# A change to a kernel

A Trainium2 kernel in raw Bass. Each change is traced through the code before it is run; then its result is given, and at the end why.

## The inputs

From the reference program:

~~~python
D_MODEL = 1024
BATCH = 1
SEQ = 512
DEPTH = 2
POOL_GROUPS = 4
POOL_GROUP_DIM = 64
POOL_WINDOWS = (2, 4, 8, 16)
D_POOL = POOL_GROUPS * POOL_GROUP_DIM
D_CONV = 256
CONV_WIDTH = 31
N_HEADS = 8
N_KV_HEADS = 2
HEAD_DIM = 64
D_ATTN = N_HEADS * HEAD_DIM
D_KV = N_KV_HEADS * HEAD_DIM
IDX_HEADS = 8
IDX_DIM = 64
TOPK_MAX = 256
Q_BLOCK = 128
ROPE_THETA = 10000.0
N_BRANCH = 3
IN_SIZES = (D_POOL, 2 * D_CONV, D_ATTN, D_KV, D_KV, IDX_HEADS * IDX_DIM, IDX_DIM, IDX_HEADS, N_BRANCH * D_MODEL)
D_IN = sum(IN_SIZES)
D_FF = 2816
FFN_CONV_WIDTH = 3
LN_EPS = 1e-5
DEEPNORM_ALPHA = (2 * DEPTH) ** 0.25
DEEPNORM_BETA = (8 * DEPTH) ** -0.25
GRID_W = 64
CTX_LEN = 256
N_EVEN = (DEPTH + 1) // 2
N_ODD = DEPTH // 2
EPS = 1e-6
RWKV_HEAD = 64
RWKV_HEADS = (3 * D_MODEL // 4) // RWKV_HEAD
RWKV_W = RWKV_HEADS * RWKV_HEAD
LORA_W = 64
LORA_A = 64
FOUR_GROUPS = 4
FOUR_W = D_MODEL - RWKV_W
FOUR_GROUP_W = FOUR_W // FOUR_GROUPS
MIX_W = RWKV_W + FOUR_W
RWKV_GN_EPS = 64e-5
def setup_inputs(seed=0):
    out = dict(first_inputs(seed))
    for name, value in second_inputs(seed + 1).items():
        if name != "x":
            out[name + "_2"] = value
    return out
def setup_inputs(seed=0):
    import zlib
    import numpy as np
    out = dict(_drawn_inputs(seed))
    spreads = {}
    factors = {'b_in': 4.073,
     'conv_dw_b': 5.036,
     'conv_ln_g': 8.0,
     'conv_ln_b': 8.0,
     'ffn_dw_b': 4.527,
     'ev_w2_2': 5.599,
     'ev_lnx_b_2': 4.477}
    for name, (base, spread) in spreads.items():
        noise = np.random.default_rng([zlib.crc32(name.encode()), seed]).standard_normal(out[name].shape)
        drawn = base * np.exp(spread * noise) if base else spread * noise
        out[name] = __import__('jax').numpy.asarray(drawn.astype(out[name].dtype))
    for name, factor in factors.items():
        out[name] = (out[name] * factor).astype(out[name].dtype)
    return out
~~~

## The kernel

This version passes the check below. Parts that the changes do not touch are left out, as marked.

~~~python
import math
from contextlib import ExitStack, contextmanager
import numpy as np
import concourse.bass as bass
from concourse import mybir
F32 = mybir.dt.float32
F32R = mybir.dt.float32r
I32 = mybir.dt.int32
ALU = mybir.AluOpType
ACT = mybir.ActivationFunctionType
AX_X = mybir.AxisListType.X
P = 128
D = 1024
KD = D // P
L = 512
# ... lines 16 to 19 left out
TAPS = 31
HEADS, HEAD_DIM = 8, 64
TOPK = min(256, L // 4)
QB = L // P
# ... lines 24 to 30 left out
RW_HEADS = 12
# ... lines 32 to 34 left out
CH = 64
NCH = T2 // CH
RET_HEADS = 8
DECAY = math.exp(-0.5)
C_POOL, C_CONV, C_Q, C_K, C_V, C_QI, C_KI, C_WI, C_GATE = 0, 256, 768, 1280, 1408, 1536, 2048, 2112, 2120
PICKED = -3.0e38
FUTURE = -2.0e38
MASKED = -1.0e30
# ... lines 43 to 74 left out
    cut = np.zeros((P, 2, POOL_TAIL))
# ... lines 76 to 136 left out
    sems, held, turn = [], None, 0
# ... lines 138 to 141 left out
def stage(nc, names, ahead=None):
    ctx = ExitStack()
    Used.turn = 1 - Used.turn
    sems = []
    if ahead:
        sems += ahead.sems
        ctx.push(ahead.held)
    sems += [ctx.enter_context(nc.semaphore(f"{n}_{Used.turn}")) for n in names.split()]
    with nc.Block() as block:
        if Used.sems:
            @block.gpsimd
            def _(pool):
                clear(pool, Used.sems)
        yield block, sems
    if Used.held:
        Used.held.close()
    Used.sems, Used.held = sems, ctx
# ... lines 159 to 164 left out
    Used.sems, Used.held = [], None
class Chain:
    def __init__(self, engine, sem):
        self.engine, self.sem, self.count = engine, sem, 0
    def then(self, instruction):
        self.count += 1
        instruction.then_inc(self.sem, 1)
        self.engine.wait_ge(self.sem, self.count)
# ... lines 173 to 181 left out
        done = 0
# ... lines 183 to 217 left out
def layer_norm(nc, x, sq, stats, psum, mean_w, gain, bias, eps, silu=False, parts=None):
# ... lines 219 to 300 left out
class NormEnd:
    NAMES = "norm_scaled norm_shifted norm_rounded rest_dve rest_pool "
    COUNT = 5
    def __init__(self, nc, sems, x, stats, gain, bias, parts):
        self.nc, self.x, self.stats, self.gain, self.bias, self.parts = nc, x, stats, gain, bias, parts
        self.scaled, self.shifted, self.rounded, self.rest_dve, self.rest_pool = sems
    def act(self, act):
        S, x = self.nc.scalar, self.x
# ... lines 309 to 331 left out
    def __init__(self, nc, ctx, name, landing, width, split=2):
        sb = lambda what, n, dt: ctx.enter_context(nc.sbuf_tensor(f"{name}_{what}", [P, n, width], dt))
        self.landing, self.split = landing, split
        self.raw = sb("raw", landing, F32)[:, :, :]
        self.hi, self.lo = [], []
        if split:
            hi, lo = sb("hi", split, F32R), sb("lo", split, F32R)
            self.hi = [hi[:, i, :] for i in range(split)]
            self.lo = [lo[:, i, :] for i in range(split)]
class Ahead:
    turn = 0
    def __init__(self, nc, ring, loads, split=0):
        Ahead.turn = (Ahead.turn + 1) % 3
        self.nc, self.ring, self.loads, self.split = nc, ring, loads, split
        self.held = ExitStack()
        self.sems = [self.held.enter_context(nc.semaphore(f"ahead{Ahead.turn}_landed{i}")) for i in range(ring.landing)]
    def send(self, sp, i):
        for place, view in self.loads[i]:
            sp.dma_start(place(self.ring.raw[:, i, :]), view).then_inc(self.sems[i], 16)
    def width(self, i):
        return sum(math.prod(view.shape[1:]) for _, view in self.loads[i])
    def hi(self, act, i):
        act.wait_ge(self.sems[i], 16 * len(self.loads[i]))
        return self.nc.scalar.activation(self.ring.hi[i][:, 0:self.width(i)], self.ring.raw[:, i, 0:self.width(i)], ACT.Identity)
    def lo(self, i):
        n = self.width(i)
        return self.nc.vector.tensor_tensor(self.ring.lo[i][:, 0:n], self.ring.raw[:, i, 0:n],
                                            self.ring.hi[i][:, 0:n].bitcast(F32), ALU.subtract)
class Products:
    def __init__(self, nc, sems, ring, loads, groups, psum, regions, raw_tiles=(), both=(), ahead=None, pieces=1, need=None):
        self.nc, self.ring, self.loads, self.groups = nc, ring, loads, groups
        n = ring.landing
        self.landed = sems[:n]
        self.hi_done, self.first_lo_done, self.lo_done, self.ready, self.by_act, self.by_dve = sems[n:n + 6]
        self.more = sems[n + 6:]
        self.psum, self.regions, self.need = psum, regions, need
        count, self.lands = [0] * n, []
        for i, parts in enumerate(loads):
            count[i % n] += 16 * len(parts)
            self.lands.append(count[i % n])
        self.width = [sum(math.prod(view.shape[1:]) for _, view in parts) for parts in loads]
        self.last_of = {g[0]: i for i, g in enumerate(groups)}
        self.split_tiles = [t for t in range(len(loads)) if t not in raw_tiles]
        self.split_at = {t: i for i, t in enumerate(self.split_tiles)}
        self.whole = set(raw_tiles) | set(both)
        self.first = min(ring.split, len(self.split_tiles))
        self.sent, self.made = (n, ahead.split) if ahead else (0, 0)
# ... lines 379 to 382 left out
    def names(ring, ahead=None):
        landed = "" if ahead else " ".join(f"weights_landed{i}" for i in range(ring.landing))
        return landed + " hi_done first_lo_done lo_done products_ready evacuated_act evacuated_dve "
    def region(self, g):
        at, width = self.regions[self.region_at[g] % len(self.regions)]
        return self.psum[:, at:at + width]
    def evacuated(self, g, who):
        return sum(x[2] == who for x in self.groups[:g + 1])
# ... lines 391 to 395 left out
    def load(self, sp, start=0, stop=None):
# ... lines 397 to 402 left out
    def send_next(self, sp, ahead):
        n, tiles = self.ring.landing, len(self.loads)
        for i in range(n):
            self.place_free(sp, max(t for t in range(tiles) if t % n == i))
            ahead.send(sp, i)
    def split_hi(self, act, i):
        if i >= len(self.split_tiles) or i < self.made:
            return
        t, n = self.split_tiles[i], self.ring.split
        act.wait_ge(self.landed[t % self.ring.landing], self.lands[t])
        if i >= n:
            act.wait_ge(self.ready, self.last_of[self.split_tiles[i - n]] + 1)
        width, pieces = self.width[t], self.pieces if i == 0 else 1
        for j in range(pieces):
            a, b = width * j // pieces, width * (j + 1) // pieces
            self.nc.scalar.activation(self.ring.hi[i % n][:, a:b], self.ring.raw[:, t % self.ring.landing, a:b], ACT.Identity)\
                .then_inc(self.hi_done, 1)
    def split_before(self, act, g):
        tile = self.groups[g][0]
        if g == 0:
            for i in range(self.ring.split):
                self.split_hi(act, i)
        elif self.groups[g - 1][0] != tile and tile in self.split_at and self.split_at[tile]:
            self.split_hi(act, self.split_at[tile] + self.ring.split - 1)
    def count(self, i):
        return i + 1 - self.made + (self.pieces - 1)
    def wait_lo(self, engine, i):
        if i < self.made:
            return
        if i < self.first:
            engine.wait_ge(self.first_lo_done, self.count(i))
        else:
            engine.wait_ge(self.lo_done, i - self.first + 1)
    def make_lo(self, engine, ops, i, done):
        t, pieces = self.split_tiles[i], self.pieces if i == 0 else 1
        n, width = self.ring.split, self.width[t]
        for j in range(pieces):
            a, b = width * j // pieces, width * (j + 1) // pieces
            engine.wait_ge(self.hi_done, self.count(i) - pieces + j + 1)
            ops.tensor_tensor(self.ring.lo[i % n][:, a:b], self.ring.raw[:, t % self.ring.landing, a:b],
                              self.ring.hi[i % n][:, a:b].bitcast(F32), ALU.subtract).then_inc(done, 1)
    def split_first(self, dve):
        for i in range(self.made, self.first):
            self.make_lo(dve, self.nc.vector, i, self.first_lo_done)
# ... lines 447 to 449 left out
    def multiply(self, pe, g):
        tile, products, who = self.groups[g]
        by_piece = g == 0 and self.pieces > 1
        if g == 0 or self.groups[g - 1][0] != tile:
            if tile in self.whole:
                pe.wait_ge(self.landed[tile % self.ring.landing], self.lands[tile])
            if tile in self.split_at and not by_piece:
                self.wait_lo(pe, self.split_at[tile])
        prior = self.region_at[g] - len(self.regions)
        if prior >= 0 and (g == 0 or self.groups[g - 1][2]):
            before = self.groups[self.finals[prior]][2]
            pe.wait_ge(self.by_act if before == "act" else self.by_dve, self.evacuated(self.finals[prior], before))
        raw = self.ring.raw[:, tile % self.ring.landing, :]
        hi = lo = None
# ... lines 464 to 476 stand in the diff
        return view if width is None else view[:, :, left:left + width]
    return place
def ffn(nc, ring, loads, groups, n_up, thirds, psum, u, cv, hidden, h, col, ahead, norm_of):
    with stage(nc, Products.names(ring, ahead) + NormEnd.NAMES + "step convolved activated multiplied rounded parted", ahead) as (block, sems):
        def need(pe, g, i):
            if i % 3 == 0:
                if g == 0:
                    norm.wait(pe, i // 3)
                elif n_up <= g < n_up + len(thirds):
                    pe.wait_ge(parted, thirds[g - n_up][0] + i // 3 + 1)
        s = Products(nc, sems, ring, loads, groups, psum, [(512 * b, 512) for b in range(8)], ahead=ahead, need=need)
        norm = norm_of(s.more[:NormEnd.COUNT])
        step, convolved, activated, multiplied, rounded, parted = s.more[NormEnd.COUNT:]
# ... lines 490 to 560 left out
def between(nc, pool_in, pool_w, pw, pool_y, conv, o, sq, stats, psum, mean_w, col, parts, ahead):
# ... lines 562 to 565 left out
    V, S = nc.vector, nc.scalar
# ... lines 567 to 639 left out
def merge_and_out(nc, ring, loads, groups, n_merge, psum, gates, early, y3, merged, wo_parts, h, ahead, next_tiles):
    with stage(nc, Products.names(ring, ahead) + "step opened merged rounded rested", ahead) as (block, sems):
# ... lines 642 to 645 left out
        step, opened, merged_, rounded, rested = s.more
# ... lines 647 to 678 left out
        def _(dve):
# ... lines 680 to 684 left out
            for m in range(KD):
                dve.wait_ge(opened, opened_by[m])
                for j in range(3):
                    g = 3 * m + j
                    dve.wait_ge(s.ready, g + 1)
                    nc.vector.tensor_tensor(y3[:, j, :], s.region(g), gates[:, j * KD + m, :], ALU.mult).then_inc(s.by_dve, 1)
                dve.wait_ge(s.by_dve, 3 * m + 3)
                chain.then(nc.vector.tensor_tensor(y3[:, 0, :], y3[:, 0, :], y3[:, 1, :], ALU.add))
                nc.vector.tensor_tensor(merged[:, m, :], y3[:, 0, :], y3[:, 2, :], ALU.add).then_inc(merged_, 1)
                dve.wait_ge(merged_, m + 1)
                if m:
                    rest(m - 1)
            rest(KD - 1)
            for m in range(KD):
# ... lines 699 to 730 stand in the diff
            @block.gpsimd
            def _(pool):
# ... lines 733 to 888 stand in the diff
        s = Products(nc, sems, ring, loads, groups, psum, regions, raw_tiles, both)
        @block.sync
        def _(sp):
            s.load(sp)
        @block.gpsimd
# ... lines 894 to 902 left out
        def _(act):
            for g, group in enumerate(groups):
                s.split_before(act, g)
                if group[2] == "act":
                    act.wait_ge(s.ready, g + 1)
                    evacuate(g, s.region(g)).then_inc(s.by_act, 1)
# ... lines 909 to 919 left out
def dense(nc, offset, n_k, moving, step=256, columns=None, start=True, stop=True):
    def product(k, i, which, part):
        def issue(raw, hi, lo, region):
            at = offset + k * step
            to = region[:, columns[0]:columns[1]] if columns else region
            return nc.tensor.matmul(to, (hi, lo)[which][:, at:at + P], moving(k)[part],
                                    start=start and k == 0 and i == 0, stop=stop and k == n_k - 1 and i == 2)
        return issue
    return [product(k, i, which, part) for k in range(n_k) for i, (which, part) in enumerate(((0, 0), (0, 1), (1, 0)))]
def moving_of(parts):
    return lambda k: (parts[0][:, k, :], parts[1][:, k, :])
# ... lines 931 to 942 left out
def transpose_in(nc, x_tokens, h, psum, ident, x_dram):
    with stage(nc, "x_landed turned taken") as (block, sems):
        x_landed, turned, taken = sems
# ... lines 946 to 968 left out
        positions_landed, step, reduced, cos_arg, made, stored = sems
# ... lines 970 to 997 left out
def first_block_layer(nc, l, w, h, parts, common, psum, rope_dram, columns):
    ident, mean_d, rot64 = common["ident"], common["mean_d"], common["rot64"]
    w_in = layer(w["w_in"], l).rearrange("(k p) n -> p k n", p=P)
# ... lines 1001 to 1028 left out
    col = lambda name, i=0: cols(columns, at[name] + i)
    whole = ExitStack()
    ring = Ring(nc, whole, "weights", 2, KD * P)
    with ExitStack() as ctx:
        sb = lambda name, shape: ctx.enter_context(nc.sbuf_tensor(name, shape, F32))
        gates = sb("gates", [P, 3 * KD, L])
        queries = sb("queries", [P, 8, L])
        q, qi = queries[:, 0:4, :], queries[:, 4:8, :]
        keys = sb("keys", [P, 3, L])
        kd, ki = keys[:, 0:2, :], keys[:, 2, :]
        v = sb("v", [P, QB, P])
        wi = sb("w_idx", [P, QB, 8])
        pool_in = sb("pool_in", [P, 2, L])
        conv = sb("conv", [P, 2, L])
        with ExitStack() as inner:
# ... lines 1044 to 1065 left out
            def by_token(start, n, bias_at, kind):
                loads.append([(block_of(0, KD, n), w_in[:, :, start:start + n])])
                made = []
                for b in range(QB):
                    for k in range(KD + 1):
                        def issue(raw, hi, lo, region, k=k, b=b):
                            out = region[:, b * n:(b + 1) * n]
                            if k == KD:
                                return nc.tensor.matmul(out, ones[:, :], vrow[:, bias_at:bias_at + n], start=False, stop=True)
                            return nc.tensor.matmul(out, h[:, k, b * P:(b + 1) * P], raw[:, k * n:(k + 1) * n],
                                                    start=k == 0, stop=False)
# ... lines 1077 to 1082 left out
            twice(C_K, "k0")
            twice(C_K + 64, "k1")
            twice(C_KI, "ki")
            by_token(C_WI, 8, P, "wi")
            wi_tile = len(loads) - 1
            for i in range(4):
# ... lines 1089 to 1096 stand in the diff
                    "ki": lambda i: ki, "qi": lambda i: qi[:, i, :]}
            bias_of = {"q": "b_q", "k0": "b_k0", "k1": "b_k1", "ki": "b_ki", "qi": "b_qi"}
            roped = [(g, home[kind](i)) for g, (kind, i) in enumerate(what) if kind in home]
            rope_at = {g: n for n, (g, _) in enumerate(roped)}
            done_at = {w_: g for g, w_ in enumerate(what)}
            def evacuate(g, region):
# ... lines 1103 to 1118 left out
            with stage(nc, names) as (block, sems):
                s = Products(nc, sems, ring, loads, groups, psum, [(512 * b, 512) for b in range(6)], (v_tile, wi_tile), pieces=4)
                rows_zeroed, rows_landed, bias_landed, rope_landed, ones_ready, columns_turned, columns_ready, turned, roped_out, step = s.more
                def transfer(engine, start):
                    engine.wait_ge(rows_zeroed, 1)
                    for view, tile, r, to in pieces[start::2]:
                        k, width = view.shape
                        engine.dma_start(rows[r:r + k, tile, to:to + width], view).then_inc(rows_landed, 16)
                @block.sync
                def _(sp):
                    s.load(sp, 0, 2)
                    transfer(sp, 0)
                    sp.dma_start(rope[:, :, :], rope_dram).then_inc(rope_landed, 16)
# ... lines 1132 to 1137 stand in the diff
                @block.tensor
                def _(pe):
                    for g in range(len(groups)):
                        s.multiply(pe, g)
                        if g == 0:
                            pe.wait_ge(rows_landed, 16 * len(pieces))
                            for i in range(3):
                                last = nc.tensor.transpose(rotated[1][:, i * P:(i + 1) * P], rows[:, i, :], ident)
# ... lines 1146 to 1148 left out
                        if g - 1 in rope_at:
                            n = rope_at[g - 1]
                            pe.wait_ge(s.by_act, s.evacuated(g - 1, "act"))
                            if n >= 2:
                                pe.wait_ge(roped_out, n - 1)
                            nc.tensor.matmul(rotated[n % 2], rot64, roped[n][1], start=True, stop=True).then_inc(turned, 1)
# ... lines 1155 to 1164 left out
                def _(dve):
# ... lines 1166 to 1173 left out
                    def turn(n):
                        x = roped[n][1]
                        dve.wait_ge(turned, n + 1)
                        chain.then(nc.vector.tensor_tensor(rope_t[:, n % 2, :], rotated[n % 2], sin, ALU.mult))
                        chain.then(nc.vector.tensor_tensor(x, x, cos, ALU.mult))
                        nc.vector.tensor_tensor(x, x, rope_t[:, n % 2, :], ALU.add).then_inc(roped_out, 1)
# ... lines 1180 to 1191 left out
                    taps, done, between_ropes = 2 * (TAPS + 1), 18, 3
# ... lines 1193 to 1195 left out
                    for n in range(len(roped)):
# ... lines 1197 to 1199 left out
                        done = min(done + between_ropes, taps)
                    for j in range(done, taps):
                        tap(j)
                    for i in range(2):
                        dve.wait_ge(s.by_act, s.evacuated(done_at[("pool", i)], "act"))
                        a, b = sums[:, 0, :], sums[:, 1, :]
                        for half in range(2):
                            ps = slice(64 * half, 64 * half + 64)
# ... lines 1208 to 1214 left out
                            cut = common["pool_cut"][ps, i * POOL_TAIL:(i + 1) * POOL_TAIL]
                            x = pool_in[ps, i, :]
                            other = sums[ps, which, 0:POOL_TAIL]
                            chain.then(nc.vector.tensor_tensor(other, src[:, 0:POOL_TAIL], cut, ALU.mult))
                            chain.then(nc.vector.scalar_tensor_tensor(x[:, POOL_TAIL:], src[:, POOL_TAIL:], 1.0 / win,
                                                                      x[:, POOL_TAIL:], ALU.mult, ALU.subtract))
# ... lines 1221 to 1230 stand in the diff
        ffn_loads = [[(block_of(0, KD, P), wu[:, :, D_FF * part + P * i:D_FF * part + P * i + P])] for i in range(KF) for part in range(2)]
        ffn_loads += [[(block_of(0, b - a, P), wd[:, a:b, P * m:P * m + P])] for m in range(KD) for a, b in thirds]
        with ExitStack() as inner:
            sbi = lambda name, shape: inner.enter_context(nc.sbuf_tensor(name, shape, F32))
            pool_y = sbi("pool_y", [P, 2, L])
            pool_w = sbi("pool_w", [P, 2, 64])
# ... lines 1237 to 1249 left out
            ahead = Ahead(nc, ring, loads, split=1)
# ... lines 1251 to 1254 left out
    with whole, ExitStack() as inner:
        hidden = [inner.enter_context(nc.sbuf_tensor(n, [P, KF, L], F32R)) for n in ("hidden_hi", "hidden_lo")]
        stats = inner.enter_context(nc.sbuf_tensor("stats1", [P, L], F32))[:, :]
        with nc.sbuf_tensor("sq1", [P, KD, L], F32) as sq:
# ... lines 1259 to 1262 left out
        groups = [(i, dense(nc, 0, KD, moving_of(parts), step=P), "act") for i in range(n_up)]
# ... lines 1264 to 1266 left out
        gain, bias = (columns[:, at[n]:at[n] + KD] for n in ("ln1_g", "ln1_b"))
# ... lines 1268 to 1281 left out
    ring = Ring(nc, ctx, "ada", 4, KD * 512, split=0)
    tiles, per_tile = 6 * DEPTH, 512 // P
    made_rows = ctx.enter_context(nc.sbuf_tensor("mod_rows", [P, 2, 512], F32))
    loads, groups = [], []
# ... lines 1286 to 1293 left out
        groups.append((i, [row_product(k) for k in range(KD)], "act"))
# ... lines 1295 to 1297 left out
    def turn(pe, i, s):
        turned, taken = s.more
        pe.wait_ge(s.by_act, i + 1)
        if i >= 2:
            pe.wait_ge(taken, i - 1)
        for c in range(per_tile):
            x = turned_at(i, c)
            last = nc.tensor.matmul(psum[:, x:x + 2], made_rows[:, i % 2, c * P:(c + 1) * P], fold, start=True, stop=True)
        last.then_inc(turned, 1)
# ... lines 1307 to 1315 left out
        turned, taken = s.more
# ... lines 1317 to 1329 left out
        spans, done = [], 1024 - sum(x[0].shape[2] for x in pieces)
# ... lines 1331 to 1333 left out
        lo, hi = spans[0][0], 1024
# ... lines 1335 to 1390 left out
def even_layer(nc, w, h, xc, common, psum, columns, at, mod, coef):
    ident = common["ident"]
    col = lambda name, i=0: cols(columns, at[name] + i)
    spill = lambda name, chunks, tokens=T2: nc.dram_tensor(name + "_spill", [P, chunks, tokens], F32, kind="Internal").ap()
    gates_dram, u_dram, o_dram, xc_dram = spill("gates", 8), spill("mixed", 20), spill("recurrence", RW_PAIRS), spill("context", KD, CTX)
    with ExitStack() as ctx:
        sb = lambda name, shape: ctx.enter_context(nc.sbuf_tensor("second_" + name, shape, F32))
        u = sb("mixed_in", [P, 20, T2])
        with ExitStack() as inner:
            sbi = lambda name, shape: inner.enter_context(nc.sbuf_tensor("second_" + name, shape, F32))
            gated = sbi("gated", [P, 10, T2])
            with ExitStack() as inner2:
                parts = [inner2.enter_context(nc.sbuf_tensor(n, [P, KD, T2], F32R)) for n in ("hn_hi", "hn_lo")]
                with nc.sbuf_tensor("stats_e", [P, T2], F32) as stats:
# ... lines 1405 to 1407 left out
                raw = inner2.enter_context(nc.sbuf_tensor("raw", [P, 2, T2], F32))
                mus = inner2.enter_context(nc.sbuf_tensor("mus", [P, 7, 20], F32))
# ... lines 1410 to 1479 left out
        sb = lambda name, shape: ctx.enter_context(nc.sbuf_tensor("second_" + name, shape, F32))
# ... lines 1481 to 1523 left out
        ps = slice(64 * hf, 64 * hf + 64)
        last = nc.tensor.matmul(out[ps, :], lhsT[ps, :], rhs[ps, :], start=start, stop=stop)
# ... lines 1526 to 1529 left out
class Recurrence:
    NAMES = "nv_ready nv_taken wau_ready wau_taken mr_ready mr_taken s_ready state_ready out_ready o_added "
    COUNT = 10
# ... lines 1533 to 1535 left out
    def __init__(self, nc, sems, i, buf, psum, eye, alone=False):
# ... lines 1537 to 1553 left out
        first = slot_of(self.i, self.starts[g])
# ... lines 1555 to 1623 left out
        b, S = self.buf, self.nc.scalar
# ... lines 1625 to 1667 left out
def rwkv(nc, w, u_dram, o_dram, xc, common, psum, col, at, columns):
    passes = 2 * RW_PAIRS
    with ExitStack() as ctx:
        sb = lambda name, *shape: ctx.enter_context(nc.sbuf_tensor("second_" + name, [P, *shape], F32))
# ... lines 1672 to 1681 left out
        V, S, PE, G = nc.vector, nc.scalar, nc.tensor, nc.gpsimd
# ... lines 1683 to 2045 left out
        sb = lambda name, shape: ctx.enter_context(nc.sbuf_tensor("second_" + name, shape, F32))
# ... lines 2047 to 2117 left out
def over_tokens(nc, offset, parts, split, step=256):
    made = []
# ... lines 2120 to 2124 left out
    loads = [[(block_of(0, KD, width), wo[:, :, width * i:width * (i + 1)])] for i in range(D // width)]
    with ExitStack() as ctx:
        parts = [ctx.enter_context(nc.sbuf_tensor(f"y{n}_{part}", [P, KD, n], F32R)) for part in ("hi", "lo")]
        split_chunks(nc, [y[:, i, :] for i in range(KD)], parts)
        groups = [(m // per, over_tokens(nc, (m % per) * P, parts, split, step=width), "act") for m in range(KD)]
        ring = Ring(nc, ctx, f"out{n}", 2, KD * width)
# ... lines 2131 to 2134 left out
        sb = lambda name, shape: ctx.enter_context(nc.sbuf_tensor("second_" + name, shape, F32))
# ... lines 2136 to 2301 left out
                    def weigh(hd):
                        dve.wait_ge(decay_ready, hd + 1)
                        if hd >= 2:
                            dve.wait_ge(o_ready, hd - 1)
                        for c in range(6):
                            n = hd * 6 + c
                            dve.wait_ge(scores_ready, n + 1)
                            if c < 2:
                                factor = far[:, hd % 2, P * (1 - c):P * (1 - c) + L]
                            else:
                                factor = near[:, hd % 2, P * (5 - c):P * (5 - c) + L]
                            nc.vector.tensor_tensor(weighed[:, hd % 2, c, :], scores(n), factor, ALU.mult).then_inc(weighted_ready, 1)
# ... lines 2314 to 2342 left out
        sb = lambda name, shape: ctx.enter_context(nc.sbuf_tensor("second_" + name, shape, F32))
# ... lines 2344 to 2374 left out
        V, S = nc.vector, nc.scalar
# ... lines 2376 to 2426 left out
        sb = lambda name, shape, dt=F32: ctx.enter_context(nc.sbuf_tensor(name, shape, dt))
        psum = ctx.enter_context(nc.psum_tensor("psum", [P, 8 * 512], F32))
# ... lines 2429 to 2432 left out
        common = {n: table[:, CONST_AT[n][0]:sum(CONST_AT[n])] for n in COMMON}
# ... lines 2434 to 2470 left out
~~~

## The check

Each version is built for the chip and then run in the instruction-level simulator with its race detector on. The run must end, and the outputs must be finite and agree with the reference within bounds. A version can fail by a data race, a semaphore race, a deadlock, NaN or inf, wrong values, a read of memory that it has not written, or a refusal by the build. The simulator fills memory that was never written with NaN and refuses most reads of bytes that still belong to an earlier tile. The race detector takes semaphore waits and drains, with what follows from them, as order. Queue order serves between TensorE's matmuls and transposes, except in the row-tile case below; on another engine it does not order a compute instruction's write after an earlier compute instruction's read, whatever the distance. It also counts as data races, when nothing orders them, two engines on one PSUM bank and 32-partition quadrant, reads included; two matmuls from different row tiles of one tiling mode into one bank and quadrant; and two Pool instructions in which different Q7 cores both read or both write the same 16 partitions, the cores being counted from each operand's start partition. A wait on an engine's compute instruction covers its earlier compute instructions. Most reads of SBUF or PSUM bytes last written under another tensor's name are refused, padding included.

## Change 1, to the kernel above

~~~diff
--- before.py
+++ after.py
@@ -464,13 +464,29 @@
         if tile in self.split_at:
             i = self.split_at[tile] % self.ring.split
             hi, lo = self.ring.hi[i], self.ring.lo[i]
-        for i, issue in enumerate(products):
+        last = self.issue(pe, g, products, 0, raw, hi, lo, by_piece)
+        last.then_inc(self.ready, 1)
+    def multiply_part(self, pe, g, part, parts):
+        tile, products, who = self.groups[g]
+        if part == 0:
+            self.wait_lo(pe, self.split_at[tile])
+            prior = g - len(self.regions)
+            if prior >= 0:
+                pe.wait_ge(self.by_act, self.evacuated(prior, "act"))
+        i = self.split_at[tile] % self.ring.split
+        n = len(products)
+        a, b = n * part // parts, n * (part + 1) // parts
+        last = self.issue(pe, g, products[a:b], a, None, self.ring.hi[i], self.ring.lo[i], False)
+        if part == parts - 1:
+            last.then_inc(self.ready, 1)
+    def issue(self, pe, g, products, first, raw, hi, lo, by_piece):
+        for i, issue in enumerate(products, first):
             if by_piece and i * self.pieces % len(products) < self.pieces:
                 pe.wait_ge(self.first_lo_done, i * self.pieces // len(products) + 1)
             if self.need:
                 self.need(pe, g, i)
             last = issue(raw, hi, lo, self.region(g))
-        last.then_inc(self.ready, 1)
+        return last
 def block_of(at, k, n, left=0, width=None):
     def place(slot):
         view = slot[:, at:at + k * n].rearrange("p (k n) -> p k n", k=k)
@@ -699,32 +715,37 @@
                 g = n_merge + m
                 dve.wait_ge(s.ready, g + 1)
                 nc.vector.scalar_tensor_tensor(h[:, m, :], h[:, m, :], ALPHA, s.region(g), ALU.mult, ALU.add).then_inc(s.by_dve, 1)
-GATES_WHILE_PICKING = (0, 3, 4, 4)
-GATES_AFTER_HEAD = ((), (5,), (5,), (5,))
-def attention(nc, q, kd, qi, ki, v, wi, o, psum, common, ring, loads, groups, evacuate):
+LATE_GATES = 14
+GATE_PARTS = 8
+PARTS_WHILE_PICKING = (0, 20, 28, 32)
+def attention(nc, q, kd, qi, ki, v, wi, o, psum, common, ring, loads, groups, evacuate, ahead):
     ident = common["ident"]
     with ExitStack() as ctx:
         sb = lambda name, shape: ctx.enter_context(nc.sbuf_tensor(name, shape, F32))
         relu = sb("relu", [P, 2, L])
         score = sb("score", [P, L])
-        left_out = score
+        left_out = sb("left_out", [P, L])
+        top8 = sb("top8", [P, 8])
         prob = sb("prob", [P, HEADS, L])
         prob_t = sb("prob_t", [P, 2, QB, 4, P])
-        top8 = sb("top8", [P, 8])
         stat = sb("stat", [P, 3, HEADS])
         names = ("logits_ready logits_taken weighted step scores_ready scores_taken max_ready "
                  "exp_ready normed turned turned_taken pv_ready o_taken")
-        places, g = {}, 0
-        for b in range(QB):
-            for place, count in [("pick", GATES_WHILE_PICKING[b])] + [(h, 1) for h in GATES_AFTER_HEAD[b]]:
-                places[b, place] = range(g, g + count)
-                g += count
-        assert g == len(groups)
-        with stage(nc, Products.names(ring) + names) as (block, sems):
-            s = Products(nc, sems, ring, loads, groups, psum, [(2 * 512, 512), (3 * 512, 512)])
+        places = [(b, h) for b in range(QB) for h in [-1] * (b > 0) + list(range(HEADS + 3))]
+        parts_at, done = {}, 0
+        for b, h in places:
+            count = PARTS_WHILE_PICKING[b] if h < 0 else 1 if h < HEADS else 0
+            parts_at[b, h] = range(done, done + count)
+            done += count
+        assert done == GATE_PARTS * len(groups)
+        with stage(nc, Products.names(ring, ahead) + names, ahead) as (block, sems):
+            s = Products(nc, sems, ring, loads, groups, psum, [(4 * 512, 512), (5 * 512, 512)], ahead=ahead)
             (logits_ready, logits_taken, weighted, step, scores_ready, scores_taken, max_ready,
              exp_ready, normed, turned, turned_taken, pv_ready, o_taken) = s.more
             bank = lambda b, n=512: psum[:, b * 512:b * 512 + n]
+            score_bank = lambda n, width: bank(n % 2, width)
+            logit_bank = lambda n, width: bank(2 + n % 2, width)
+            half_of = lambda h: slice(64 * (h % 2), 64 * (h % 2) + 64)
             @block.sync
             def _(sp):
                 s.load(sp)
@@ -733,156 +754,155 @@
                 s.split_lo(pool)
             @block.tensor
             def _(pe):
-                def logits(b, h, idx):
-                    ps = slice(64 * (h % 2), 64 * (h % 2) + 64)
-                    if h < 2:
-                        pe.wait_ge(scores_taken, (b - 1) * HEADS + HEADS - 1 + h)
-                    else:
-                        pe.wait_ge(logits_taken, idx - 1)
-                    nc.tensor.matmul(bank(idx % 2, (b + 1) * P), qi[ps, h // 2, b * P:(b + 1) * P],
+                def scores(b, h):
+                    n, ps = b * HEADS + h, half_of(h)
+                    if n >= 2:
+                        pe.wait_ge(scores_taken, n - 1)
+                    nc.tensor.matmul(score_bank(n, (b + 1) * P), q[ps, h // 2, b * P:(b + 1) * P],
+                                     kd[ps, h // 4, 0:(b + 1) * P], start=True, stop=True).then_inc(scores_ready, 1)
+                def logits(b, i):
+                    n, h = (b - 1) * HEADS + i, i ^ 1
+                    ps = half_of(h)
+                    if n >= 2:
+                        pe.wait_ge(logits_taken, n - 1)
+                    nc.tensor.matmul(logit_bank(n, (b + 1) * P), qi[ps, h // 2, b * P:(b + 1) * P],
                                      ki[ps, 0:(b + 1) * P], start=True, stop=True).then_inc(logits_ready, 1)
-                def scores(b, h):
-                    n = b * HEADS + h
-                    ps = slice(64 * (h % 2), 64 * (h % 2) + 64)
-                    if h >= 2:
-                        pe.wait_ge(scores_taken, n - 1)
-                    elif b:
-                        pe.wait_ge(logits_taken, (b - 1) * HEADS + HEADS - 1 + h)
-                    nc.tensor.matmul(bank(n % 2, (b + 1) * P), q[ps, h // 2, b * P:(b + 1) * P],
-                                     kd[ps, h // 4, 0:(b + 1) * P], start=True, stop=True).then_inc(scores_ready, 1)
                 def turn(b, h):
                     n = b * HEADS + h
                     pe.wait_ge(normed, n + 1)
-                    if n >= 2:
-                        pe.wait_ge(turned_taken, n - 1)
-                    for s in range(b + 1):
-                        last = nc.tensor.transpose(psum[:, (4 + n % 2) * 512 + s * P:(4 + n % 2) * 512 + (s + 1) * P],
-                                                   prob[:, h, s * P:(s + 1) * P], ident)
+                    if n >= 1:
+                        pe.wait_ge(turned_taken, n)
+                    for s_ in range(b + 1):
+                        last = nc.tensor.transpose(bank(6)[:, s_ * P:(s_ + 1) * P], prob[:, h, s_ * P:(s_ + 1) * P], ident)
                     last.then_inc(turned, 1)
                 def values(b, n):
                     done = 2 * b + n
                     pe.wait_ge(turned_taken, b * HEADS + 4 * n + 4)
-                    if done >= 2:
-                        pe.wait_ge(o_taken, done - 1)
-                    for e in range(2):
-                        for s in range(b + 1):
-                            last = nc.tensor.matmul(psum[64 * e:64 * e + 64, (6 + done % 2) * 512:(6 + done % 2) * 512 + 2 * P],
-                                                    v[:, s, 64 * n:64 * n + 64], prob_t[:, n, s, e::2, :],
-                                                    start=s == 0, stop=s == b)
+                    if done >= 1:
+                        pe.wait_ge(o_taken, done)
+                    for s_ in range(b + 1):
+                        for e in range(2):
+                            last = nc.tensor.matmul(bank(7, 2 * P)[64 * e:64 * e + 64, :], v[:, s_, 64 * n:64 * n + 64],
+                                                    prob_t[:, n, s_, e::2, :], start=s_ == 0, stop=s_ == b)
                     last.then_inc(pv_ready, 1)
-                idx = 0
-                for b in range(QB):
-                    if b:
-                        for h in range(HEADS):
-                            logits(b, h, idx)
-                            idx += 1
-                    for g in places[b, "pick"]:
-                        s.multiply(pe, g)
-                    for h in range(HEADS + 3):
-                        if h < HEADS:
-                            scores(b, h)
-                        if h >= 3:
-                            turn(b, h - 3)
-                            if (h - 3) % 4 == 3:
-                                values(b, (h - 3) // 4)
-                        for g in places.get((b, h), ()):
-                            s.multiply(pe, g)
+                def ahead_of(b, h):
+                    scores(b, h)
+                    if b + 1 < QB:
+                        logits(b + 1, h)
+                ahead_of(0, 0)
+                for b, h in places:
+                    if h < 0:
+                        ahead_of(b, 0)
+                    elif h + 1 < HEADS:
+                        ahead_of(b, h + 1)
+                    for part in parts_at[b, h]:
+                        s.multiply_part(pe, part // GATE_PARTS, part % GATE_PARTS, GATE_PARTS)
+                    if h >= 3:
+                        turn(b, h - 3)
+                    if h in (7, HEADS + 2):
+                        values(b, h // HEADS)
             @block.scalar
             def _(act):
-                idx = 0
                 taken = 0
-                def take_groups(until):
+                def take_gates(stop):
                     nonlocal taken
-                    while taken < until:
-                        if taken:
-                            s.split_before(act, taken)
+                    while GATE_PARTS * (taken + 1) <= stop:
                         act.wait_ge(s.ready, taken + 1)
                         evacuate(taken, s.region(taken)).then_inc(s.by_act, 1)
+                        s.split_hi(act, taken + ring.split)
                         taken += 1
-                for i in range(ring.split):
-                    s.split_hi(act, i)
-                for b in range(QB):
-                    if b:
-                        for h in range(HEADS):
-                            act.wait_ge(logits_ready, idx + 1)
-                            if idx >= 2:
-                                act.wait_ge(weighted, idx - 1)
-                            nc.scalar.activation(relu[:, idx % 2, 0:(b + 1) * P], bank(idx % 2, (b + 1) * P), ACT.Relu,
-                                                 scale=(HEAD_DIM * HEADS) ** -0.5).then_inc(logits_taken, 1)
-                            idx += 1
-                    if b:
-                        take_groups(places[b, "pick"].stop)
-                    def exp(h):
-                        act.wait_ge(max_ready, b * HEADS + h + 1)
-                        x = prob[:, h, 0:(b + 1) * P]
-                        nc.scalar.activation(x, x, ACT.Exp, bias=stat[:, 0, h:h + 1], accum_out=stat[:, 1, h:h + 1])\
-                            .then_inc(exp_ready, 1)
-                    def take(h):
-                        n = b * HEADS + h
-                        act.wait_ge(turned, n + 1)
-                        if b and h % 4 == 0:
-                            act.wait_ge(pv_ready, 2 * (b - 1) + h // 4 + 1)
-                        nc.scalar.activation(prob_t[:, h // 4, 0:b + 1, h % 4, :],
-                                             bank(4 + n % 2, (b + 1) * P).rearrange("p (s n) -> p s n", n=P), ACT.Identity)\
-                            .then_inc(turned_taken, 1)
-                    for h in range(HEADS + 3):
-                        if h < HEADS:
-                            exp(h)
-                        if h >= 3:
-                            take(h - 3)
-                        if places.get((b, h - 1)):
-                            take_groups(places[b, h - 1].stop)
+                def rectify(b, i):
+                    n = (b - 1) * HEADS + i
+                    act.wait_ge(logits_ready, n + 1)
+                    if n >= 2:
+                        act.wait_ge(weighted, n - 1)
+                    nc.scalar.activation(relu[:, n % 2, 0:(b + 1) * P], logit_bank(n, (b + 1) * P), ACT.Relu,
+                                         scale=(HEAD_DIM * HEADS) ** -0.5).then_inc(logits_taken, 1)
+                def exp(b, h):
+                    act.wait_ge(max_ready, b * HEADS + h + 1)
+                    x = prob[:, h, 0:(b + 1) * P]
+                    nc.scalar.activation(x, x, ACT.Exp, bias=stat[:, 0, h:h + 1], accum_out=stat[:, 1, h:h + 1])\
+                        .then_inc(exp_ready, 1)
+                def take(b, h):
+                    n = b * HEADS + h
+                    act.wait_ge(turned, n + 1)
+                    if b and h % 4 == 0:
+                        act.wait_ge(pv_ready, 2 * (b - 1) + h // 4 + 1)
+                    nc.scalar.activation(prob_t[:, h // 4, 0:b + 1, h % 4, :],
+                                         bank(6, (b + 1) * P).rearrange("p (s n) -> p s n", n=P), ACT.Identity)\
+                        .then_inc(turned_taken, 1)
+                for b, h in places:
+                    if 0 <= h < HEADS:
+                        if b + 1 < QB:
+                            rectify(b + 1, h)
+                        exp(b, h)
+                    if h >= 3:
+                        take(b, h - 3)
+                    if (b, h) == (0, 0):
+                        for i in range(ring.split):
+                            s.split_hi(act, i)
+                    take_gates(parts_at[b, h].stop if h < 0 else parts_at[b, h].start)
+                take_gates(GATE_PARTS * len(groups))
             @block.vector
             def _(dve):
-                s.split_first(dve)
                 chain = Chain(dve, step)
-                idx = 0
-                for b in range(QB):
+                def weigh(b, i):
+                    n, S, h = (b - 1) * HEADS + i, (b + 1) * P, i ^ 1
+                    dve.wait_ge(logits_taken, n + 1)
+                    if i == 0:
+                        made = nc.vector.tensor_scalar(score[:, 0:S], relu[:, n % 2, 0:S], wi[:, b, h:h + 1], None, ALU.mult)
+                    else:
+                        dve.wait_ge(weighted, n)
+                        made = nc.vector.scalar_tensor_tensor(score[:, 0:S], relu[:, n % 2, 0:S], wi[:, b, h:h + 1],
+                                                              score[:, 0:S], ALU.mult, ALU.add)
+                    made.then_inc(weighted, 1)
+                def pick(b):
                     S = (b + 1) * P
+                    dve.wait_ge(weighted, b * HEADS)
+                    diag = score[:, b * P:S]
+                    chain.then(nc.vector.tensor_tensor(diag, diag, common["future"], ALU.add))
+                    for _ in range(TOPK // 8):
+                        chain.then(nc.vector.max(top8[:, :], score[:, 0:S]))
+                        chain.then(nc.vector.match_replace(score[:, 0:S], top8[:, :], score[:, 0:S], PICKED))
+                    chain.then(nc.vector.tensor_scalar(left_out[:, 0:S], score[:, 0:S], -2.5e38, MASKED, ALU.is_gt, ALU.mult))
+                def peak(b, h):
+                    n, S = b * HEADS + h, (b + 1) * P
+                    dve.wait_ge(scores_ready, n + 1)
                     if b:
-                        for h in range(HEADS):
-                            dve.wait_ge(logits_taken, idx + 1)
-                            if h == 0:
-                                made = nc.vector.tensor_scalar(score[:, 0:S], relu[:, idx % 2, 0:S], wi[:, b, 0:1], None, ALU.mult)
-                            else:
-                                made = nc.vector.scalar_tensor_tensor(score[:, 0:S], relu[:, idx % 2, 0:S], wi[:, b, h:h + 1],
-                                                                      score[:, 0:S], ALU.mult, ALU.add)
-                            made.then_inc(weighted, 1)
-                            idx += 1
-                            dve.wait_ge(weighted, idx)
-                        diag = score[:, b * P:S]
-                        chain.then(nc.vector.tensor_tensor(diag, diag, common["future"], ALU.add))
-                        for _ in range(TOPK // 8):
-                            chain.then(nc.vector.max(top8[:, :], score[:, 0:S]))
-                            chain.then(nc.vector.match_replace(score[:, 0:S], top8[:, :], score[:, 0:S], PICKED))
-                        chain.then(nc.vector.tensor_scalar(left_out[:, 0:S], score[:, 0:S], -2.5e38, MASKED, ALU.is_gt, ALU.mult))
-                    else:
-                        chain.then(nc.vector.tensor_copy(left_out[:, 0:P], common["masked"]))
-                    def peak(h):
-                        n = b * HEADS + h
-                        dve.wait_ge(scores_ready, n + 1)
-                        if b:
-                            dve.wait_ge(turned, n - HEADS + 1)
-                        nc.vector.scalar_tensor_tensor(prob[:, h, 0:S], bank(n % 2, S), HEAD_DIM ** -0.5, left_out[:, 0:S],
-                                                       ALU.mult, ALU.add).then_inc(scores_taken, 1)
-                        dve.wait_ge(scores_taken, n + 1)
-                        nc.vector.tensor_reduce(stat[:, 0, h:h + 1], prob[:, h, 0:S], AX_X, ALU.max, negate=True)\
-                            .then_inc(max_ready, 1)
-                    def norm(h):
-                        dve.wait_ge(exp_ready, b * HEADS + h + 1)
-                        chain.then(nc.vector.reciprocal(stat[:, 2, h:h + 1], stat[:, 1, h:h + 1]))
-                        nc.vector.tensor_scalar(prob[:, h, 0:S], prob[:, h, 0:S], stat[:, 2, h:h + 1], None, ALU.mult)\
-                            .then_inc(normed, 1)
-                    for h in range(HEADS + 2):
+                        dve.wait_ge(turned, n - HEADS + 1)
+                    nc.vector.scalar_tensor_tensor(prob[:, h, 0:S], score_bank(n, S), HEAD_DIM ** -0.5, left_out[:, 0:S],
+                                                   ALU.mult, ALU.add).then_inc(scores_taken, 1)
+                    dve.wait_ge(scores_taken, n + 1)
+                    nc.vector.tensor_reduce(stat[:, 0, h:h + 1], prob[:, h, 0:S], AX_X, ALU.max, negate=True)\
+                        .then_inc(max_ready, 1)
+                def norm(b, h):
+                    S = (b + 1) * P
+                    dve.wait_ge(exp_ready, b * HEADS + h + 1)
+                    chain.then(nc.vector.reciprocal(stat[:, 2, h:h + 1], stat[:, 1, h:h + 1]))
+                    nc.vector.tensor_scalar(prob[:, h, 0:S], prob[:, h, 0:S], stat[:, 2, h:h + 1], None, ALU.mult)\
+                        .then_inc(normed, 1)
+                def take_values(b, n):
+                    done = 2 * b + n
+                    dve.wait_ge(pv_ready, done + 1)
+                    nc.vector.tensor_copy(o[:, 2 * n:2 * n + 2, b * P:(b + 1) * P],
+                                          bank(7, 2 * P).rearrange("p (c n) -> p c n", c=2)).then_inc(o_taken, 1)
+                chain.then(nc.vector.tensor_copy(left_out[:, 0:P], common["masked"]))
+                for b, h in places:
+                    if h < 0:
+                        if b == 1:
+                            s.split_first(dve)
+                        pick(b)
+                        take_values(b - 1, 1)
+                    elif h < HEADS + 2:
                         if h < HEADS:
-                            peak(h)
+                            peak(b, h)
+                            if b + 1 < QB:
+                                weigh(b + 1, h)
                         if h >= 2:
-                            norm(h - 2)
-                    for n in range(2):
-                        done = 2 * b + n
-                        dve.wait_ge(pv_ready, done + 1)
-                        nc.vector.tensor_copy(o[:, 2 * n:2 * n + 2, b * P:S],
-                                              bank(6 + done % 2, 2 * P).rearrange("p (c n) -> p c n", c=2)).then_inc(o_taken, 1)
+                            norm(b, h - 2)
+                        if h == HEADS + 1:
+                            take_values(b, 0)
+                take_values(QB - 1, 1)
 def product_stage(nc, ring, loads, groups, psum, regions, evacuate, also_pe=None, also_dve=None,
                   also_act=None, more="", raw_tiles=(), both=()):
     with stage(nc, Products.names(ring) + more) as (block, sems):
@@ -1089,8 +1109,9 @@
                 chunk(C_QI + P * i, "qi", i)
             by_token(C_V, P, 0, "v")
             v_tile = len(loads) - 1
-            late = sum(GATES_WHILE_PICKING) + sum(len(x) for x in GATES_AFTER_HEAD)
-            early = 3 * KD - late
+            early = 3 * KD - LATE_GATES
+            gate_loads = [[(block_of(0, KD, P), w_in[:, :, C_GATE + P * i:C_GATE + P * (i + 1)])] for i in range(early, 3 * KD)]
+            gate_tiles = Ahead(nc, ring, gate_loads)
             for i in range(early):
                 chunk(C_GATE + P * i, "gate", i)
             home = {"q": lambda i: q[:, i, :], "k0": lambda i: kd[:, 0, :], "k1": lambda i: kd[:, 1, :],
@@ -1132,6 +1153,7 @@
                     sp.dma_start(vrow[:, 0:P], b_in[C_V:C_V + P].rearrange("(o p) -> o p", o=1)).then_inc(bias_landed, 16)
                     sp.dma_start(vrow[:, P:P + 8], b_in[C_WI:C_WI + 8].rearrange("(o p) -> o p", o=1)).then_inc(bias_landed, 16)
                     s.load(sp, 2)
+                    s.send_next(sp, gate_tiles)
                 @block.gpsimd
                 def _(pool):
                     s.split_lo(pool)
@@ -1221,10 +1243,10 @@
                             chain.then(nc.vector.tensor_tensor(x[:, 0:POOL_TAIL], other, x[:, 0:POOL_TAIL], ALU.subtract))
         o = sb("o", [P, 4, L])
         with ExitStack() as inner:
-            loads = [[(block_of(0, KD, P), w_in[:, :, C_GATE + P * i:C_GATE + P * (i + 1)])] for i in range(early, 3 * KD)]
-            groups = [(i, dense(nc, 0, KD, moving_of(parts), step=P), "act") for i in range(late)]
-            attention(nc, q, kd, qi, ki, v, wi, o, psum, common, ring, loads, groups,
-                      lambda g, region: nc.scalar.activation(gates[:, early + g, :], region, ACT.Identity, bias=col("b_gate", early + g)))
+            groups = [(i, dense(nc, 0, KD, moving_of(parts), step=P), "act") for i in range(LATE_GATES)]
+            attention(nc, q, kd, qi, ki, v, wi, o, psum, common, ring, gate_loads, groups,
+                      lambda g, region: nc.scalar.activation(gates[:, early + g, :], region, ACT.Identity, bias=col("b_gate", early + g)),
+                      gate_tiles)
         wu = layer(w["w_up"], l).rearrange("(k p) n -> p k n", p=P)
         wd = layer(w["w_down"], l).rearrange("(k p) n -> p k n", p=P)
         thirds = ((0, 8), (8, 15), (15, 22))
~~~

### Trace

1. The hunks, in order.
 - `Products`: `multiply` hands its loop to `issue`; new `multiply_part` runs one eighth of a group and waits on lo, `by_act`; it increments `ready` on the last part.
 - Constants: 14 late gates, 8 parts each, parts while picking (0, 20, 28, 32).
 - `attention` set-up: `left_out` gets its own [128, 512] buffer; `places` and `parts_at`; `ahead` enters `stage` and `Products`; gate regions move to banks 4 and 5.
 - PE: scores on banks 0/1, logits on 2/3 with heads swapped by `i ^ 1`, transposes on bank 6, values on bank 7.
 - ACT: `take_gates`, `rectify`, `exp`, `take`; first `split_hi` calls at place (0, 0).
 - DVE: `weigh`, `pick`, `peak`, `norm`, `take_values`; `split_first` moves from the start to a place.
 - `first_block_layer`: `gate_loads`, an `Ahead` named `gate_tiles`, `send_next` after the projection loads, new call arguments.

2. `multiply` after the split. `issue(pe, g, products, 0, ...)` enumerates from 0 and returns `last`, and `last.then_inc(self.ready, 1)` follows. The piece waits and `need` calls keep their indices. The old behaviour is intact for the other stages.

3. `multiply_part` for 24 products (8 k by 3): part 0 takes products 0 to 2, part 4 takes 12 to 14, part 7 takes 21 to 23 and increments `ready`. Do start and stop stay right? They are fixed inside each closure by `k` and `i`, so product 0 alone starts and product 23 alone stops. Interleaved matmuls go to banks 0 to 3, 6 and 7, never 4 or 5, so no other start clears the group's bits.

4. Count of parts. Block 0 has no -1 place, because `[-1] * (b > 0)` is empty. It gives 8 parts for h = 0 to 7; block 1 gives 20 + 8, block 2 gives 28 + 8, block 3 gives 32 + 8. The sum is 112 = 8 * 14, so the assertion holds. `parts_at[0, 0]` is range(0, 1): gate 0's part 0 sits at the very first place.

5. Banks. Does scores or logits put two row tiles in one bank? Scores: n = 8b + h, bank h % 2, partitions 64 * (h % 2), so bank 0 always has row tile 0 and bank 1 row tile 64. Logits: bank 2 + i % 2 with h = i ^ 1, so bank 2 always has row tile 64 and bank 3 row tile 0. Each bank stays with one row tile.

6. Bank reuse. `scores_taken >= n - 1` covers DVE's read of score n - 2; `logits_taken >= n - 1` covers ACT's read of logit n - 2. Bank 6: `turned_taken >= n` before transpose n. Bank 7: `o_taken >= done`. The two halves of `values` now interleave, but e = 0 writes partitions 0-63 and e = 1 writes 64-127. The Trainium skill's PSUM page says groups in different quadrants of one bank are independent, so neither start spoils the other.

7. The `Ahead` hand-off. `gate_tiles` has split 0, so `self.sent, self.made` becomes (2, 0). `stage` puts `ahead.sems` first in `sems`, so `self.landed = sems[:2]` are the semaphores that `send` increments, and `names` then drops its own landed entries. Tiles 0 and 1 land at 16 each, which matches `lands`. The body of `place_free` is left out.

8. Who makes the hi and lo of tiles 0 and 1? ACT runs `s.split_hi(act, i)` for i = 0, 1 at place (0, 0), after `rectify(1, 0)` and `exp(0, 0)`. Lo is made by `split_first`: `for i in range(self.made, self.first)`, that is 0 and 1, with `self.first_lo_done`. `self.first` is min(2, 14) = 2. For later tiles the counter is `lo_done`, and `wait_lo` reads it as `i - self.first + 1`, so Pool's part begins at tile 2; the body of `split_lo` is left out, but tiles 0 and 1 are counted on `first_lo_done`.

9. When does DVE call `split_first`? The only call is under `if h < 0:` then `if b == 1:`, that is at place (1, -1), after all eleven places of block 0. When does PE need it? At (0, 0), `multiply_part(0, 0, 8)` calls `self.wait_lo(pe, 0)`: `made` is 0, 0 < `first`, so PE waits for `first_lo_done >= count(0)` = 1. Can DVE get from (0, 0) to (1, -1) while PE stands there?

10. By hand.
 - PE before the loop: scores(0, 0), logits(1, 0). Place (0, 0): `ahead_of(0, 1)` issues scores(0, 1) and logits(1, 1), neither with a wait (n = 1). Then part 0 waits on `first_lo_done >= 1`. So far `scores_ready` = 2 and `logits_ready` = 2.
 - ACT (0, 0): rectify n = 0, exp(0, 0), two `split_hi`, `take_gates(0)` takes nothing. (0, 1): rectify n = 1, exp(0, 1), `take_gates(1)` fails 8 <= 1. (0, 2): rectify n = 2 waits `logits_ready >= 3`.
 - DVE: copy of the mask, (0, 0): peak, weigh; (0, 1): peak with `scores_ready >= 2`, weigh with `logits_taken >= 2`. (0, 2): `peak(0, 2)` waits `scores_ready >= 3`.
 - scores(0, 2) and logits(1, 2) come from `ahead_of(0, 2)` at PE's place (0, 1), behind the blocked wait.
 PE waits on DVE's `split_first`, and DVE waits on PE's third score. The cycle closes.

11. Could anything else raise `first_lo_done`? Printed increments come only through `make_lo` with that argument in `split_first`; the removed `s.split_first(dve)` at the head of the vector block was the call that kept this wait satisfiable. A piecewise count does not help, since `pieces` is 1 here. Gate 0 cannot start later, because `parts_at[0, 0]` is not empty.

12. The remaining places. `take_gates` at the -1 places uses `stop` and would take gates 1 and 2 at stop 28 without trouble, and `split_hi(taken + 2)` follows each. `left_out` for block 0 is written by the mask copy before the first `peak`, and `chain.then` waits on it. `weigh` at i = 0 overwrites `score`, which `pick` of the previous block has finished through the chain's waits. `prob_t` reuse waits on `pv_ready`. None of these changes the cycle.

13. Weighing: banks, counts and the hand-off close. The late `split_first` stops the kernel on every schedule at the second and third heads of block 0, before any gate product, so a hang is forecast, found when the simulator stops.

Verdict before the run: it deadlocks (chance of passing: 3 in 100).

### Result

The version deadlocked.

~~~text
DeadlockException: Deadlock detected!
simulate(): machine quiescent with 56 timeline(s) still parked — deadlock:
  core 0 I-2141: parked on SemWait { wait: SyncWait { sync_type: semaphore, id: 143, ant_name: Some("hi_done_1"), wait_mode: sem_ge_imm, wait_value: Some(3), wait_reg: None }, receive_overhead_ns: 35 }
  core 0 I-2171: parked on SemWait { wait: SyncWait { sync_type: semaphore, id: 144, ant_name: Some("first_lo_done_1"), wait_mode: sem_ge_imm, wait_value: Some(1), wait_reg: None }, receive_overhead_ns: 29 }
[cut]
~~~

## Trying a fix

Steps 9 and 10 found it: PE's park is `first_lo_done_1` at 1; Pool's `hi_done_1` at 3 follows. `split_first` must run at place (0, 0), after `peak(0, 0)`: at the block's head it would wait for `split_hi`, which stands behind `exp(0, 0)`.

~~~diff
--- before.py
+++ after.py
@@ -890,6 +890,4 @@
                 for b, h in places:
                     if h < 0:
-                        if b == 1:
-                            s.split_first(dve)
                         pick(b)
                         take_values(b - 1, 1)
@@ -899,4 +897,6 @@
                             if b + 1 < QB:
                                 weigh(b + 1, h)
+                            if (b, h) == (0, 0):
+                                s.split_first(dve)
                         if h >= 2:
                             norm(b, h - 2)
~~~

The first peak and weigh need only products that PE issues before its wait. ACT then passes `exp(0, 0)`, makes both hi tiles, and DVE raises `first_lo_done` to 2. Later gates count through: at (1, -1) ACT takes gates 1 and 2 and makes tiles 3 and 4 while PE waits. The remaining risk is in the hand-off, where the bodies of `place_free` and `load` are left out, or in a race that the hang hid. Chance of passing: 86 in 100.

The patched version passed the check.

The run bears out the placement and its later counts, and showed no race; the patched version was not run on a chip. The patch cures the fault and keeps every part of the change: only DVE's `split_first` moves. Place (0, 1), after `weigh`, would also do by the printed waits, so "must run at place (0, 0)" is too strict; it was not tried, nor was either hunk alone. At (1, -1) PE's waits reach only tile 3: gate 4 begins at part 32, at place (1, 4), so PE need not be waiting while ACT makes tile 4. That Pool's park "follows" rests on the left-out body of `split_lo`, so it is likely.

## Why change 1 failed

In-order queues decide the case: an engine standing at a semaphore wait issues nothing behind it, so the work that raises the semaphore must need nothing from there. The rule comes from the code and the message. The printed message shows no park of DVE or ACT; that side of the cycle is read from the code. Before the change, the head call of `split_first` and ACT's first splits, ahead of block 0's `exp` calls, stood clear of the heads. The semaphore cycle would hang a chip as well; not run.

The trace in hindsight. The trace's forecast was right, and by the real cause. Steps 9 and 10 decided it. Recounted: 8 + 28 + 36 + 40 = 112 parts, and `self.first` is 2, both as stated. Steps 7 and 8 left `place_free` and `split_lo` unseen; the parked wait for `hi_done` at 3 fits step 8's reading that Pool starts at tile 2. The patched version keeps the bank layout, the part counts and the hand-off from `gate_tiles`, and its pass bears them out in the simulator. No second fault showed in the run.

To carry over. When a change moves a producer's call later in one engine's queue or its consumer earlier in another's, run every queue on the path by hand to the consumer's first wait and check that neither the producer nor anything ahead of it needs, directly or through a third engine, work queued behind that wait.
